# A change to a kernel

A Trainium2 kernel in Tile for eight cores. Each change is traced through the code before it is run; then its result is given, and at the end why.

## The inputs

From the reference program:

~~~python
D_MODEL = 1024
BATCH = 1
SEQ = 512
DEPTH = 2
GRID_W = 64
CTX_LEN = 256
N_MIXERS = 2
N_HEADS = 16
N_KV_HEADS = 4
HEAD_DIM = 64
GROUP = N_HEADS // N_KV_HEADS
Q_WIDTH = N_HEADS * HEAD_DIM
KV_WIDTH = N_KV_HEADS * HEAD_DIM
WINDOW = 128
BLOCK = 128
SPAN = BLOCK + 2 * WINDOW
ROPE_BASE = 10000.0
AXIS_DIM = HEAD_DIM // 2
FOURIER_GROUPS = 4
FOURIER_GROUP_CH = D_MODEL // FOURIER_GROUPS
D_FF = 2816
N_MOD = 9
LN_EPS = 1e-5
ALPHA = (2.0 * DEPTH) ** 0.25
BETA = (8.0 * DEPTH) ** -0.25
NEG_INF = -1e30
N_ATTN_LAYERS = (DEPTH + N_MIXERS - 1) // N_MIXERS
N_FOURIER_LAYERS = (DEPTH + N_MIXERS - 2) // N_MIXERS
kernel_name = "hybrid_window_sink_gqa_fnet_macaron_deepnorm"
_drawn_inputs = setup_float32
def setup_float32(seed: int = 0) -> dict:
    key = jax.random.key(0)
    ks = jax.random.split(key, 16)
    def nrm(k, shape, s):
        return jax.random.normal(k, shape, jnp.float32) * s
    qkv_w = Q_WIDTH + 2 * KV_WIDTH
    return {
        "x": nrm(ks[0], (BATCH, SEQ, D_MODEL), 1.0),
        "c": nrm(ks[1], (BATCH, D_MODEL), 1.0),
        "ctx": nrm(ks[2], (BATCH, CTX_LEN, D_MODEL), 1.0),
        "c_ctx": nrm(ks[3], (D_MODEL,), 1.0),
        "mod_w": nrm(ks[4], (DEPTH, D_MODEL, N_MOD * D_MODEL), D_MODEL ** -0.5),
        "mod_b": nrm(ks[5], (DEPTH, N_MOD * D_MODEL), 0.02),
        "ln_g": 1.0 + nrm(ks[6], (DEPTH, 3, D_MODEL), 0.02),
        "ln_b": nrm(ks[7], (DEPTH, 3, D_MODEL), 0.02),
        "ffn_wi": nrm(ks[8], (DEPTH, 2, D_MODEL, 2 * D_FF), D_MODEL ** -0.5),
        "ffn_wo": nrm(ks[9], (DEPTH, 2, D_FF, D_MODEL), BETA * D_FF ** -0.5),
        "attn_wqkv": nrm(ks[10], (N_ATTN_LAYERS, D_MODEL, qkv_w), D_MODEL ** -0.5),
        "attn_bqkv": nrm(ks[11], (N_ATTN_LAYERS, qkv_w), 0.02),
        "attn_wo": nrm(ks[12], (N_ATTN_LAYERS, Q_WIDTH, D_MODEL), BETA * Q_WIDTH ** -0.5),
        "attn_sink": nrm(ks[13], (N_ATTN_LAYERS, N_HEADS), 1.0),
        "fourier_wo": nrm(ks[14], (N_FOURIER_LAYERS, D_MODEL, D_MODEL), BETA * D_MODEL ** -0.5),
    }
def setup_float32(seed=0):
    import zlib
    import numpy as np
    out = dict(_drawn_inputs(seed))
    spreads = {}
    factors = {'mod_b': 4.112, 'attn_bqkv': 8.0, 'attn_sink': 8.0}
    for name, (base, spread) in spreads.items():
        noise = np.random.default_rng([zlib.crc32(name.encode()), seed]).standard_normal(out[name].shape)
        drawn = base * np.exp(spread * noise) if base else spread * noise
        out[name] = __import__('jax').numpy.asarray(drawn.astype(out[name].dtype))
    for name, factor in factors.items():
        out[name] = (out[name] * factor).astype(out[name].dtype)
    return out
def setup_inputs():
    return {k: jnp.asarray(v).astype(jnp.bfloat16) for k, v in setup_float32(0).items()}
~~~

## The kernel

This version passes the check below. Parts that the changes do not touch are left out, as marked.

~~~python
import math
import ml_dtypes
import numpy as np
import concourse.bass as bass
import concourse.tile as tile
from concourse import mybir
BF = mybir.dt.bfloat16
F32 = mybir.dt.float32
I32 = mybir.dt.int32
ACT = mybir.ActivationFunctionType
ALU = mybir.AluOpType
AX = mybir.AxisListType
ENG = mybir.EngineType
GROUPS = [list(range(8))]
CORES = ("core_a", "core_b", "hbm")
# ... lines 16 to 18 left out
FJ = [(0, 128), (128, 128), (256, 96)]
def input_shard_spec():
    return {
        "c": (None, CORES),
# ... lines 23 to 30 stand in the diff
    ident = np.eye(128, dtype=np.float32)
    row, col = np.arange(128)[:, None], np.arange(128)[None, :]
    upper = np.where(col > row, NEG, 0.0)
    lower = np.where(col < row, NEG, 0.0)
# ... lines 35 to 61 left out
    csl = np.stack([np.cos(a512), -np.sin(a512)], 0) / math.sqrt(512.0)
    csl = csl.reshape(2, 4, 128, 512).transpose(2, 0, 1, 3).reshape(128, 4096).astype(bf)
    return small, rope, csg, csl
def kernel(tc, ins, outs):
# ... lines 66 to 73 left out
    pending = []
    def pump(inst, n=1):
        for _ in range(n):
            if not pending:
                return
            for d in pending.pop(0)():
                tc.add_manual_dep(
                    d.ins, inst.ins.name,
                    mybir.DependencyInfo(mybir.DependencyClass.Sync, mybir.DependencyReason.DATA),
                    reason="spread the loads",
                )
    with (
        tc.sbuf_pool(name="const", bufs=1) as cp,
        tc.sbuf_pool(name="wts", bufs=2) as wp,
        tc.sbuf_pool(name="work", bufs=2) as wk,
        tc.psum_pool(name="psum", bufs=1) as pp,
    ):
        def mm_bank(shape, dt=F32):
# ... lines 92 to 109 stand in the diff
        ):
            sems = list(col.sems)
            def exchange(dst, src, **kw):
                sem = sems.pop(0)
                inc = col.remote_dma_broadcast_einops(dst, src, remote_sem=sem, **kw)
# ... lines 115 to 123 stand in the diff
            m_lo = small[:, 256:384]
            sel = [small[:, 384:512], small[:, 512:640]]
            x_raw = cp.tile([128, 6, 1024], BF, name="x_raw", tag="x_raw")
            vec_raw = cp.tile([96, 3, 128], BF, name="vec_raw")
            nc.sync.dma_start(out=small[:, 0:128], in_=small_d[:, 0:128])
            nc.sync.dma_start(out=x_raw[:, 4, :], in_=ins["ctx"][0, 0:128])
            nc.sync.dma_start(out=x_raw[:, 5, :], in_=ins["ctx"][0, 128:256])
            nc.sync.dma_start(out=vec_raw[0:72, 0, :], in_=ins["mod_b"][0, :].rearrange("(k p) -> k p", p=128))
            pid = nc.sync.partition_id()
            wi_t, wo_t = {}, {}
            def load_ffn(k, l, i):
                si = ins["ffn_wi"][l, i].rearrange("(c p) f -> p c f", p=128)
                so = ins["ffn_wo"][l, i]
# ... lines 137 to 141 left out
                def wo(j0, j1):
                    if k not in wo_t:
                        wo_t[k] = wp.tile([128, 3, 1024], BF, name="wo")
# ... lines 145 to 150 left out
                return parts, [lambda j=j: wo(j, j + 1) for j in range(3)]
            ls_i, ls_o = load_ffn(0, 0, 0)
            def load_mod(l, c0, c1):
                return [nc.sync.dma_start(out=modw[:, c0:c1], in_=ins["mod_w"][l, :, c0:c1])]
            wqkv = cp.tile([128, 8, 256], BF, name="wqkv")
            wsrc = ins["attn_wqkv"][0].rearrange("(c p) f -> p c f", p=128)
# ... lines 157 to 165 stand in the diff
                if not csl_box:
                    csl_box.append(cp.tile([128, 2, 4, 512], BF, name="csl", tag="x_raw"))
                return [nc.sync.dma_start(out=csl_box[0][:, i].rearrange("p b l -> p (b l)"),
                                          in_=csl_d[:, i * 2048:(i + 1) * 2048])]
            def load_attn_small():
                return [
                    nc.sync.dma_start(out=small[:, 128:640], in_=small_d[:, 128:640]),
                    nc.sync.dma_start(out=bqkv[:, 0:1], in_=ab[bass.ds(pid * 128, 128)].unsqueeze(1)),
                    nc.sync.dma_start(out=bqkv[0:64, 1:2], in_=ab[bass.ds((pid // 2) * 64 + 1024, 64)].unsqueeze(1)),
                    nc.sync.dma_start(out=bqkv[64:128, 1:2], in_=ab[bass.ds((pid // 2) * 64 + 1280, 64)].unsqueeze(1)),
                    nc.sync.dma_start(out=sink_b[:], in_=ins["attn_sink"][0:1, bass.ds(pid * 2, 2)].to_broadcast([128, 2])),
                    nc.sync.dma_start(out=rope[:], in_=rope_d[:, :]),
                ]
            def load_kv():
# ... lines 180 to 182 left out
                ]
            def load_q():
                return [nc.sync.dma_start(out=wqkv[:, :, 0:128], in_=wsrc[:, :, bass.ds(pid * 128, 128)])]
# ... lines 186 to 193 stand in the diff
            nc.scalar.activation(sc[:], cc[:], ACT.Silu)
            vecs = cp.tile([128, 3, 96], F32, name="vecs")
            def vec_T(i, rows):
                ps = misc_bank([128, 128], BF)
                nc.tensor.transpose(ps[:, 0:rows], vec_raw[0:rows, i, :], ident[0:rows, 0:rows])
                nc.vector.tensor_copy(vecs[:, i, 0:rows], ps[:, 0:rows])
            modv = [cp.tile([128, 72, 2], F32, name="modv0"), cp.tile([128, 72, 1], F32, name="modv1")]
            def mods_send(l, k0, k1, rx, nv):
                nk = k1 - k0
                ps = misc_bank([128, nk * nv])
                for k in range(nk):
                    nc.tensor.matmul(ps[:, k * nv:(k + 1) * nv], modw[:, (k0 + k) * 128:(k0 + k + 1) * 128],
                                     sc[:, 0:nv], start=True, stop=True)
                tx = cp.tile([128, nk * nv], F32, name=f"mod_tx{l}_{k0}")
                cpy = nc.vector.tensor_copy(tx[:], ps[:])
                exchange(rx[:], tx[:], repeat="R p f -> S p R f")
                return cpy
            def mods_recv(l, k0, k1, rx, nv):
                nk = k1 - k0
                dst = modv[l][:, k0:k1, :]
                red = wk.tile([128, nk * nv], F32, name="mod_red")
                nc.vector.tensor_reduce(red[:], rx[:].rearrange("p r f -> p f r"), axis=AX.X, op=ALU.add)
                nc.vector.tensor_tensor(dst, red[:].rearrange("p (k v) -> p k v", v=nv),
                                        vecs[:, l, k0:k1].unsqueeze(2).to_broadcast([128, nk, nv]), op=ALU.add)
            def modvec(l, j, v=0):
                return modv[l][:, j * 8:(j + 1) * 8, v]
            xT = cp.tile([128, 8, 6, 128], BF, name="xT")
            XA = cp.tile([128, 8, 6, 16], F32, name="XA")
            sc1 = cp.tile([128, 8, 2], F32, name="sc1")
            g_half = cp.tile([128, 8, 2], F32, name="g_half")
            def prep_x(b0):
                for b in (b0, b0 + 1):
                    ps = mm_bank([128, 8, 128], BF)
                    for c in range(8):
                        nc.tensor.transpose(ps[:, c, :], x_raw[:, b, c * 128:(c + 1) * 128], ident)
                    if b % 2:
                        nc.vector.tensor_copy(xT[:, :, b, :], ps[:])
                    else:
                        nc.scalar.copy(xT[:, :, b, :], ps[:])
                for b in (b0, b0 + 1):
                    nc.vector.tensor_scalar(XA[:, :, b, :], xT[:, :, b, bass.ds(pidv * 16, 16)], ALPHA, None, op0=ALU.mult)
            def mod_x(b0, v, eng):
                for c, e in enumerate(eng):
                    o = xT[:, c, b0:b0 + 2, :]
                    if e == "A":
                        nc.scalar.activation(o, o, ACT.Identity, bias=modv[0][:, c, v:v + 1], scale=sc1[:, c, v:v + 1])
# ... lines 240 to 249 stand in the diff
                for f in hooks.get(p, ()):
                    f()
            def reduce_out(n, gate, rs_dst, matmuls, loads, hooks):
                T = 8 * n
                for half in range(2):
                    src = wk.tile([128, 8, 4, n], BF, name="rs_src", tag=f"rs_src{n}", bufs=3)
# ... lines 256 to 262 stand in the diff
            def ffn(wid, rhs, n, gate, rs_dst, hooks={}, loads=4):
                T = 8 * n
                wa, wg = wi_t[wid]
                wo = wo_t[wid]
                hid = wk.tile([128, 3, T], BF, name="hid", tag=f"hid{n}")
                for j, (f0, m) in enumerate(FJ):
                    pg = mm_bank([128, T])
                    for c in range(8):
                        nc.tensor.matmul(pg[0:m, :], wg[:, c, f0:f0 + m], rhs(c), start=c == 0, stop=c == 7)
                    sg = wk.tile([128, T], BF, name="sg", tag=f"sg{n}")
                    nc.scalar.activation(sg[0:m, :], pg[0:m, :], ACT.Silu)
                    run(hooks, f"g{j}")
                    pa = mm_bank([128, T])
                    for c in range(8):
                        nc.tensor.matmul(pa[0:m, :], wa[:, c, f0:f0 + m], rhs(c), start=c == 0, stop=c == 7)
                    run(hooks, f"a{j}")
                    nc.vector.tensor_tensor(hid[0:m, j, :], pa[0:m, :], sg[0:m, :], op=ALU.mult)
                    run(hooks, f"h{j}")
                def matmuls(ps, c):
                    for j, (f0, m) in enumerate(FJ):
# ... lines 283 to 357 stand in the diff
                    hooks.setdefault(p, []).append(f)
                return hooks
            def lnrow(kind, l, i):
                o = (48 if kind == "b" else 0) + (l * 3 + i) * 8
                return vecs[:, 2, o:o + 8]
            def ln_params(l, i, ml, mj, v, nm):
                p = cp.tile([128, 4, 8], F32, name=f"lnp_{nm}")
                g, b = lnrow("g", l, i), lnrow("b", l, i)
                t = wk.tile([128, 8], F32, name="lnp_t")
                nc.vector.tensor_scalar(t[:], modvec(ml, 3 * mj + 1, v), 1.0, None, op0=ALU.add)
                nc.vector.tensor_tensor(p[:, 1], t[:], b, op=ALU.mult)
                nc.vector.scalar_tensor_tensor(p[:, 0], t[:], 0.375, g, op0=ALU.mult, op1=ALU.mult)
                nc.vector.tensor_tensor(p[:, 1], p[:, 1], modvec(ml, 3 * mj, v), op=ALU.add)
                nc.vector.tensor_scalar(p[:, 2], g, 0.375 * ALPHA, None, op0=ALU.mult)
                nc.vector.tensor_scalar(p[:, 3], b, ALPHA, None, op0=ALU.mult)
                return p[:, 0], p[:, 1], p[:, 2], p[:, 3]
            def half_gate(l, j, nm):
                t = cp.tile([128, 8], F32, name=f"gate_{nm}")
                nc.vector.tensor_scalar(t[:], modvec(l, 3 * j + 2), 0.5, None, op0=ALU.mult)
# ... lines 377 to 385 stand in the diff
            def load_x(b):
                return [nc.sync.dma_start(out=x_raw[:, b:b + 2, :],
                                          in_=ins["x"][0, b * 128:b * 128 + 256, :].rearrange("(b p) d -> p b d", p=128))]
            def load_ln():
                return [nc.sync.dma_start(out=vec_raw[0:48, 2, :], in_=ins["ln_g"].rearrange("l i (k p) -> (l i k) p", p=128)),
                        nc.sync.dma_start(out=vec_raw[48:96, 2, :], in_=ins["ln_b"].rearrange("l i (k p) -> (l i k) p", p=128))]
            pending += [ls_i[0], ls_i[1], lambda: load_mod(0, 2048, 3072), ls_i[2], ls_i[3], lambda: load_x(0)] + ls_o
            pump(cpy, len(pending))
            mods_recv(0, 0, 16, mod_rx[0], 2)
# ... lines 395 to 408 stand in the diff
                v = xT[:, :, b0:b0 + 2, :].rearrange("p c b (r t) -> p c r b t", r=8)
                return lambda c: v[:, c]
            def gate_recv():
                mods_recv(0, 16, 24, mod_rx[1], 2)
                nc.vector.tensor_scalar(g_half[:], modv[0][:, 16:24, :], 0.5, None, op0=ALU.mult)
            prm = {}
            def params0():
# ... lines 416 to 436 stand in the diff
            nc.vector.tensor_copy(bq[:, 1:2], bqkv[:, 1:2])
            qT = cp.tile([65, 4, 2, 128], BF, name="qT")
            kT = cp.tile([65, 6, 128], BF, name="kT")
            nc.gpsimd.memset(kT[64:65, :, :], 1.0)
            vt = cp.tile([128, 6, 65], BF, name="vt")
            nc.gpsimd.memset(vt[:, :, 64:65], 1.0)
# ... lines 443 to 452 stand in the diff
                    for c in range(8):
                        nc.tensor.matmul(ps[:], wqkv[:, c, which * 128:(which + 1) * 128], rhs(c), start=c == 0, stop=c == 7)
                    ev = wk.tile([128, nb, 8, 16], BF, name=f"qkv_ev{which}", tag=f"qkv_ev{which}")
                    nc.scalar.activation(ev[:], ps[:].rearrange("p (r b t) -> p b r t", r=8, b=nb), ACT.Identity,
                                         bias=bq[:, which:which + 1], scale=0.125 if which == 0 else 1.0)
                    evs[which] = ev
                for which in evs:
                    ev = evs[which]
                    evf = ev[:].rearrange("p b r t -> p (b r t)")
                    for h in ((0, 1) if which == 0 else (0,)):
                        pr = mm_bank([128, T])
                        nc.tensor.matmul(pr[:], sel[h], evf, start=True, stop=True)
                        dst = qT[0:64, b0:b0 + nb, h, :] if which == 0 else kT[0:64, b0:b0 + nb, :]
                        if b0 >= 4:
                            nc.vector.tensor_copy(dst, pr[0:64, :].rearrange("p (b t) -> p b t", b=nb))
                        else:
                            rt = wk.tile([128, T], BF, name="rt", tag="rt")
                            nc.vector.tensor_tensor(rt[:], pr[:], rope[:, b0 * 128:b0 * 128 + T], op=ALU.mult)
                            nc.vector.tensor_tensor(dst, rt[0:64, :].rearrange("p (b t) -> p b t", b=nb),
                                                    rt[64:128, :].rearrange("p (b t) -> p b t", b=nb), op=ALU.add)
# ... lines 473 to 479 left out
            def scores_max(b):
# ... lines 481 to 500 left out
            def exp_scores(b):
# ... lines 502 to 511 left out
                for i0 in range(0, len(keys), 2):
# ... lines 513 to 522 left out
                    nc.scalar.activation(PT[:, i0:i0 + g].rearrange("p g h q -> p g (h q)"), ps[:, 0:g, :], ACT.Exp)
                nc.scalar.activation(es[:], es[:], ACT.Exp)
                probs[b] = (PT, es)
            def weigh(b):
                PT, es = probs.pop(b)
                keys = keys_of(b)
                po = mm_bank([128, 2, 65])
# ... lines 530 to 532 left out
                den = wk.tile([128, 2], F32, name="den")
                nc.vector.tensor_tensor(den[:], es[:], po[:, :, 64], op=ALU.add)
                nc.vector.reciprocal(den[:], den[:])
                on = wk.tile([128, 2, 64], BF, name="on")
                for h in range(2):
                    nc.vector.tensor_scalar(on[:, h, :], po[:, h, 0:64], den[:, h:h + 1], None, op0=ALU.mult)
                probs[b] = on
            def turn(b):
# ... lines 541 to 561 stand in the diff
            scores_max(1)
            scores_max(2)
            exp_scores(1)
# ... lines 565 to 592 stand in the diff
                        nc.vector.tensor_tensor(h[:, 2 * i:2 * i + 2, d, :].rearrange("p g (c t) -> p g c t", c=2),
# ... lines 594 to 608 stand in the diff
                    ps = mm_bank([128, 256])
                    for c in range(2):
                        nc.tensor.matmul(ps[:], hc[:, c, b, :], csg[:, c, :], start=c == 0, stop=c == 1)
                    if b % 2:
# ... lines 613 to 648 stand in the diff
                    ps = mm_bank([n, 8, 128], BF)
                    for c in range(8):
                        nc.tensor.transpose(ps[:, c, :], h[:, c, :], ident)
# ... lines 652 to 666 stand in the diff
~~~

## The check

Each version is built for the chip and then run in the instruction-level simulator with its race detector on. The run must end, and the outputs must be finite and agree with the reference within bounds. A version can fail by a data race, a semaphore race, a deadlock, NaN or inf, wrong values, a read of memory that it has not written, or a refusal by the build. The simulator fills memory that was never written with NaN and refuses most reads of bytes that still belong to an earlier tile. Tile gives a tile its slot at its first write; tiles of one tag take their slots in the order in which the code first writes them, while other ready work may be reordered; a deadlock over slots is found when the kernel is built.

## Change 1, to the kernel above

~~~diff
--- before.py
+++ after.py
@@ -23,8 +23,6 @@
         "c_ctx": (CORES,),
         "mod_w": (None, CORES, None),
         "ffn_wo": (None, None, CORES, None),
-        "attn_wo": (None, CORES, None),
-        "fourier_wo": (None, CORES, None),
     }
 def _tables():
     bf = ml_dtypes.bfloat16
@@ -92,18 +90,22 @@
             return pp.tile(shape, dt, name="mm", tag="mm", bufs=7)
         def misc_bank(shape, dt=F32):
             return pp.tile(shape, dt, name="misc", tag="misc", bufs=1)
-        chunks = [(0, 2), (2, 2)]
         modw = cp.tile([128, 9216], BF, name="modw")
-        fin = [modw[0:32, 0:8192].rearrange("p (r f) -> p r f", r=8), cp.tile([32, 8, 1024], BF, name="fin_1")[:]]
+        fwo = modw[:, 0:8192].rearrange("p (r f) -> p r f", r=8)
+        awo = cp.tile([128, 8, 1024], BF, name="awo")
+        fin = {0: awo[0:32], 2: awo[32:48], 3: awo[64:80]}
         mod_rx = [cp.tile([128, 8, w], F32, name=f"mod_rx{i}") for i, w in enumerate((32, 16, 96, 72))]
-        rs_buf = {b0: [cp.tile([128, 8, nb * 64], BF, name=f"rs_{b0}_{i}")[:] for i in range(2)] for b0, nb in chunks + [(4, 2)]}
-        ag_buf = {b0: [cp.tile([128, 8, nb * 64], BF, name=f"ag_{b0}_{i}")[:] for i in range(2)] for b0, nb in chunks + [(4, 2)]}
-        fr_buf = {b0: cp.tile([128, 8, nb * 32], BF, name=f"fr_{b0}")[:] for b0, nb in chunks}
-        shared = fin + [t[:] for t in mod_rx]
+        whole, split = [(0, 2), (2, 2)], [(0, 2), (2, 1), (3, 1)]
+        every = [(0, 2), (2, 2), (2, 1), (3, 1), (4, 2)]
+        rs_buf = {k: [cp.tile([128, 8, k[1] * 64], BF, name=f"rs_{k[0]}_{k[1]}_{i}")[:] for i in range(2)] for k in every}
+        ag_buf = {k: [cp.tile([128, 8, k[1] * 64], BF, name=f"ag_{k[0]}_{i}")[:] for i in range(2)] for k in whole + [(4, 2)]}
+        ox_buf = {k: cp.tile([128, 8, k[1] * 16], BF, name=f"ox_{k[0]}")[:] for k in whole}
+        fr_buf = {k: cp.tile([128, 8, k[1] * 32], BF, name=f"fr_{k[0]}")[:] for k in split}
+        shared = list(fin.values()) + [t[:] for t in mod_rx]
         for d in (rs_buf, ag_buf):
             shared += [t for v in d.values() for t in v]
-        shared += list(fr_buf.values())
-        n_ex = 4 + 4 + len(chunks) * 22
+        shared += list(ox_buf.values()) + list(fr_buf.values())
+        n_ex = 54
         with (
             tc.manual_schedule(),
             tc.collective(replica_groups=GROUPS, shared_outs=shared, sems=n_ex) as col,
@@ -115,9 +117,9 @@
                 col.wait_inc(sem, inc, acquire=[dst])
             cc = cp.tile([128, 2], BF, name="cc")
             nc.sync.dma_start(out=modw[:, 0:2048], in_=ins["mod_w"][0, :, 0:2048])
+            nc.scalar.dma_start(out=cc[:, 0:1], in_=ins["c"][0, :].unsqueeze(1))
+            nc.scalar.dma_start(out=cc[:, 1:2], in_=ins["c_ctx"][:].unsqueeze(1))
             nc.scalar.preload_act_table(ACT.Silu)
-            nc.sync.dma_start(out=cc[:, 0:1], in_=ins["c"][0, :].unsqueeze(1))
-            nc.sync.dma_start(out=cc[:, 1:2], in_=ins["c_ctx"][:].unsqueeze(1))
             small = cp.tile([128, 640], BF, name="small")
             ident = small[:, 0:128]
             m_up = small[:, 128:256]
@@ -157,9 +159,7 @@
             bqkv = cp.tile([128, 2], BF, name="bqkv")
             sink_b = cp.tile([128, 2], BF, name="sink_b")
             rope = cp.tile([128, 512], BF, name="rope")
-            awo = cp.tile([128, 1024], BF, name="awo")
             csg = cp.tile([128, 2, 256], BF, name="csg")
-            fwo = cp.tile([128, 1024], BF, name="fwo")
             ab = ins["attn_bqkv"][0]
             csl_box = []
             def load_csl(i):
@@ -186,8 +186,9 @@
             def load_fourier():
                 return [
                     nc.sync.dma_start(out=csg[:].rearrange("p c m -> p (c m)"), in_=csg_d[bass.ds(pid * 128, 128), :]),
-                    nc.sync.dma_start(out=fwo[:], in_=ins["fourier_wo"][0]),
                 ]
+            def load_full(dst, src, r):
+                return [nc.sync.dma_start(out=dst[:, r:r + 4, :], in_=src[r * 128:r * 128 + 512, :].rearrange("(r p) f -> p r f", p=128))]
             ones = cp.tile([128, 128], BF, name="ones")
             nc.vector.memset(ones[:], 1.0 / 1024.0)
             sc = cp.tile([128, 2], BF, name="sc")
@@ -240,10 +241,10 @@
                     else:
                         g = nc.vector if e == "V" else nc.gpsimd
                         g.tensor_scalar(o, o, sc1[:, c, v:v + 1], modv[0][:, c, v:v + 1], op0=ALU.mult, op1=ALU.add)
-            def evac(c, src, ps, gate):
+            def evac(c, src, ps, gate, dve):
                 d = src[:, :, c % 4, :]
                 i = ps.rearrange("p (s t) -> p s t", s=8)
-                if c % 2:
+                if c in dve:
                     return nc.vector.tensor_scalar(d, i, gate[:, c:c + 1], None, op0=ALU.mult)
                 return nc.scalar.activation(d, i, ACT.Identity, scale=gate[:, c:c + 1])
             def run(hooks, p):
@@ -256,7 +257,7 @@
                     for c in range(half * 4, half * 4 + 4):
                         ps = mm_bank([128, T])
                         matmuls(ps, c)
-                        last = evac(c, src, ps[:], gate)
+                        last = evac(c, src, ps[:], gate, (3, 7) if n == 32 else (1, 3, 5, 7))
                         run(hooks, f"d{c}")
                     exchange(rs_dst[half], src[:].rearrange("p s c t -> p s (c t)"), rearrange="R p S f -> S p R f")
                 pump(last, loads)
@@ -283,75 +284,90 @@
                         nc.tensor.matmul(ps[:], wo[0:m, j, c * 128:(c + 1) * 128], hid[0:m, j, :],
                                          start=j == 0, stop=j == 2)
                 reduce_out(n, gate, rs_dst, matmuls, loads, hooks)
-            def proj(wo, rhs_ap, n, gate, rs_dst, loads=2, hooks={}):
-                def matmuls(ps, c):
-                    nc.tensor.matmul(ps[:], wo[:, c * 128:(c + 1) * 128], rhs_ap, start=True, stop=True)
-                reduce_out(n, gate, rs_dst, matmuls, loads, hooks)
-            def layer_norm(rx, n, xa, prm, h_out, keep=True):
+            def sum_up(rx, n, xa):
                 W = 4 * n
-                zz = wk.tile([128, 8, 2, n], BF, name="zz", tag=f"zz{n}")
-                z = zz[:, :, 0, :]
-                box = {}
-                def gather(i):
+                def gather(i, z):
                     r = rx[i]
-                    cs = slice(i * 4, i * 4 + 4)
                     s1 = wk.tile([128, 4, W], BF, name="s1", tag=f"s1{n}")
                     nc.vector.tensor_tensor(s1[:], r[:, 0:4, :], r[:, 4:8, :], op=ALU.add)
                     s2 = wk.tile([128, 2, W], BF, name="s2", tag=f"s2{n}")
                     nc.vector.tensor_tensor(s2[:], s1[:, 0:2, :], s1[:, 2:4, :], op=ALU.add)
                     s3 = wk.tile([128, W], BF, name="s3", tag=f"s3{n}")
                     nc.vector.tensor_tensor(s3[:], s2[:, 0, :], s2[:, 1, :], op=ALU.add)
-                    nc.vector.tensor_tensor(z[:, cs], s3[:].rearrange("p (c t) -> p c t", c=4), xa[:, cs], op=ALU.add)
-                    nc.scalar.activation(zz[:, cs, 1, :], z[:, cs], ACT.Square)
+                    nc.vector.tensor_tensor(z, s3[:].rearrange("p (c t) -> p c t", c=4), xa[:, i * 4:i * 4 + 4], op=ALU.add)
+                return gather
+            def project(wo, rx, n, xa, gate):
+                def gather(i, z):
+                    ps = mm_bank([128, 4, n])
+                    for c in range(4):
+                        o = (i * 4 + c) * 128
+                        for r in range(8):
+                            nc.tensor.matmul(ps[:, c, :], wo[:, r, o:o + 128], rx[:, r, :], start=r == 0, stop=r == 7)
+                    t = wk.tile([128, 4, n], F32, name="gy", tag=f"gy{n}")
+                    cs = slice(i * 4, i * 4 + 4)
+                    nc.vector.tensor_tensor(t[:], ps[:], gate[:, cs].unsqueeze(2).to_broadcast([128, 4, n]), op=ALU.mult)
+                    nc.vector.tensor_tensor(z, t[:], xa[:, cs], op=ALU.add)
+                return gather
+            def layer_norm(fetch, n, xa, prm, h_out, keep=True):
+                zz = wk.tile([128, 8, 2, n], BF, name="zz", tag=f"zz{n}")
+                z = zz[:, :, 0, :]
+                zc = wk.tile([128, 8, n], F32, name="zc", tag=f"zc{n}")
+                zg = wk.tile([128, 8, n], F32, name="zg", tag=f"zg{n}")
+                box = {}
+                H = [slice(0, 4), slice(4, 8)]
+                def row(v, k=4):
+                    return v[:].unsqueeze(1).to_broadcast([128, k, n])
+                def col(v, cs=slice(0, 8)):
+                    return v[:, cs].unsqueeze(2).to_broadcast([128, cs.stop - cs.start, n])
+                def gather(i):
+                    fetch(i, z[:, H[i]])
+                    nc.scalar.activation(zz[:, H[i], 1, :], z[:, H[i]], ACT.Square)
                 def stats():
                     ps = misc_bank([128, 2, n])
                     box["ps"] = ps
                     for c in range(8):
                         nc.tensor.matmul(ps[:], ones[:], zz[:, c], start=c == 0, stop=c == 7)
                 def rdev():
+                    G = prm[0]
                     mu, e2 = box["ps"][:, 0, :], box["ps"][:, 1, :]
-                    v, t, y, m, mr = (wk.tile([128, n], F32, name=f"ln_{k}", tag=f"ln_{k}{n}") for k in "vtymr")
+                    v, t, y, m = (wk.tile([128, n], F32, name=f"ln_{k}", tag=f"ln_{k}{n}") for k in "vtym")
+                    box["y"] = y
                     nc.vector.tensor_copy(m[:], mu)
                     nc.vector.tensor_tensor(t[:], m[:], m[:], op=ALU.mult)
+                    nc.vector.tensor_tensor(zc[:, H[0]], z[:, H[0]], row(m), op=ALU.subtract)
                     nc.vector.scalar_tensor_tensor(v[:], e2, EPS, t[:], op0=ALU.add, op1=ALU.subtract)
+                    nc.vector.tensor_tensor(zc[:, H[1]], z[:, H[1]], row(m), op=ALU.subtract)
                     nc.vector.tensor_scalar(v[:], v[:], EPS, None, op0=ALU.max)
+                    nc.vector.tensor_tensor(zg[:, H[0]], zc[:, H[0]], col(G, H[0]), op=ALU.mult)
                     nc.vector.tensor_scalar(y[:].bitcast(I32), v[:].bitcast(I32), -0.5, 1597463007.0, op0=ALU.mult, op1=ALU.add)
+                    nc.vector.tensor_tensor(zg[:, H[1]], zc[:, H[1]], col(G, H[1]), op=ALU.mult)
                     nc.vector.tensor_tensor(t[:], y[:], y[:], op=ALU.mult)
                     nc.vector.tensor_tensor(t[:], t[:], v[:], op=ALU.mult)
                     nc.vector.scalar_tensor_tensor(t[:], t[:], -10.0 / 3.0, t[:], op0=ALU.add, op1=ALU.mult)
                     nc.vector.scalar_tensor_tensor(y[:], t[:], 5.0, y[:], op0=ALU.add, op1=ALU.mult)
-                    nc.vector.tensor_tensor(mr[:], m[:], y[:], op=ALU.mult)
-                    box["y"], box["mr"] = y, mr
+                    if keep:
+                        nc.gpsimd.tensor_tensor(zc[:], zc[:], col(prm[2]), op=ALU.mult)
                 def apply():
-                    y, mr = box["y"], box["mr"]
-                    G, B, GA, BA = prm
-                    zn = wk.tile([128, 8, n], F32, name="zn", tag=f"zn{n}")
-                    hb = wk.tile([128, 8, n], F32, name="hb", tag=f"hb{n}")
-                    H = [slice(0, 4), slice(4, 8)]
-                    def row(v):
-                        return v[:].unsqueeze(1).to_broadcast([128, 4, n])
-                    def col(v, cs):
-                        return v[:, cs].unsqueeze(2).to_broadcast([128, 4, n])
+                    y = box["y"]
+                    B = prm[1]
                     for cs in H:
-                        nc.vector.tensor_tensor(zn[:, cs], z[:, cs], row(y), op=ALU.mult)
-                    for cs in H:
-                        nc.vector.tensor_tensor(zn[:, cs], zn[:, cs], row(mr), op=ALU.subtract)
-                    for cs in H:
-                        nc.vector.tensor_tensor(hb[:, cs], zn[:, cs], col(G, cs), op=ALU.mult)
+                        nc.vector.tensor_tensor(zg[:, cs], zg[:, cs], row(y), op=ALU.mult)
                     for i, cs in enumerate(H):
-                        h_out(i, hb[:, cs], col(B, cs))
+                        h_out(i, zg[:, cs], col(B, cs))
                     if keep:
-                        for cs in H:
-                            nc.gpsimd.tensor_tensor(zn[:, cs], zn[:, cs], col(GA, cs), op=ALU.mult)
-                            nc.gpsimd.tensor_tensor(xa[:, cs], zn[:, cs], col(BA, cs), op=ALU.add)
+                        nc.gpsimd.tensor_tensor(zc[:], zc[:], row(y, 8), op=ALU.mult)
+                        nc.gpsimd.tensor_tensor(xa, zc[:], col(prm[3]), op=ALU.add)
                 return lambda: gather(0), lambda: gather(1), stats, rdev, apply
-            def ln_ag(b0, nb, prm):
+            def ln_ag(b0, nb, prm, fetch=None):
                 n = nb * 16
+                xa = xa_of(b0, nb)
                 def h_out(i, hb, B):
                     h = wk.tile([128, 4, n], BF, name="h", tag=f"h{n}", bufs=4)
                     nc.vector.tensor_tensor(h[:], hb, B, op=ALU.add)
-                    exchange(ag_buf[b0][i], h[:].rearrange("p c t -> p (c t)"), repeat="R p f -> S p R f")
-                return layer_norm(rs_buf[b0], n, xa_of(b0, nb), prm, h_out)
+                    exchange(ag_buf[b0, nb][i], h[:].rearrange("p c t -> p (c t)"), repeat="R p f -> S p R f")
+                return layer_norm(fetch or sum_up(rs_buf[b0, nb], n, xa), n, xa, prm, h_out)
+            def ln_own(b0, nb, prm, wo, gate):
+                return ln_ag(b0, nb, prm, project(wo, ox_buf[b0, nb], nb * 16, xa_of(b0, nb), gate))
             def hooked(steps, at=("a0", "a0", "a1", "h1", "h2", "d0"), extra={}):
                 hooks = {k: list(v) for k, v in extra.items()}
                 for p, f in zip(at, steps):
@@ -377,9 +393,11 @@
                 return t[:]
             def xa_of(b0, nb):
                 return XA[:, :, b0:b0 + nb, :].rearrange("p c b t -> p c (b t)")
-            def ag_rhs(b0):
-                t = [v.rearrange("p r (c t) -> p c r t", c=4) for v in ag_buf[b0]]
-                return lambda c: t[c // 4][:, c % 4]
+            def ag_rhs(b0, nb, sub=None):
+                t = [v.rearrange("p r (c b t) -> p c r b t", c=4, b=nb) for v in ag_buf[b0, nb]]
+                if sub is None:
+                    return lambda c: t[c // 4][:, c % 4]
+                return lambda c: t[c // 4][:, c % 4, :, sub, :]
             cpy = mods_send(0, 0, 16, mod_rx[0], 2)
             prep_x(4)
             vec_T(0, 72)
@@ -395,14 +413,15 @@
             nc.vector.tensor_scalar(sc1[:], modv[0][:, 8:16, :], 1.0, None, op0=ALU.add)
             mod_x(4, 1, "VAVGVAVV")
             pending += [lambda: load_mod(0, 3072, 6144), lambda: load_mod(0, 6144, 9216), load_ln, lambda: load_x(2)]
-            pending += [load_kv, load_attn_small, load_q, lambda: [nc.sync.dma_start(out=awo[:], in_=ins["attn_wo"][0])],
+            pending += [load_kv, load_attn_small, load_q, lambda: load_full(awo, ins["attn_wo"][0], 0), lambda: load_full(awo, ins["attn_wo"][0], 4),
                         lambda: [nc.sync.dma_start(out=vec_raw[0:72, 1, :], in_=ins["mod_b"][1, :].rearrange("(k p) -> k p", p=128))]]
             pending += [lambda i=i: load_mod(1, i * 2304, (i + 1) * 2304) for i in range(4)]
             for k, l, i in ((1, 0, 1), (2, 1, 0)):
                 for ls in load_ffn(k, l, i):
                     pending += ls
                 if k == 2:
-                    pending += [load_fourier, lambda: load_csl(0), lambda: load_csl(1)]
+                    pending += [load_fourier, lambda: load_csl(0), lambda: load_csl(1),
+                                lambda: load_full(fwo, ins["fourier_wo"][0], 0), lambda: load_full(fwo, ins["fourier_wo"][0], 4)]
             for ls in load_ffn(3, 1, 1):
                 pending += ls
             def rhs0(b0):
@@ -416,21 +435,23 @@
                 mods_recv(0, 24, 72, mod_rx[2], 2)
                 prm["c"] = ln_params(0, 0, 0, 1, 1, "c")
                 prm["f1"] = ln_params(0, 0, 0, 1, 0, "f1")
-            ffn(0, rhs0(4), 32, g_half[:, :, 1], rs_buf[4], {
-                "a0": [lambda: mods_send(0, 16, 24, mod_rx[1], 2)],
-                "a1": [gate_recv], "h1": [lambda: prep_x(0)], "h2": [lambda: mod_x(0, 0, "VAVGVAVG")]}, loads=4)
-            ffn(0, rhs0(0), 32, g_half[:, :, 0], rs_buf[0], {
-                "a1": [lambda: mods_send(0, 24, 72, mod_rx[2], 2), lambda: vec_T(2, 96)],
+            def gate_send():
+                pump(mods_send(0, 16, 24, mod_rx[1], 2), 4)
+            ffn(0, rhs0(4), 32, g_half[:, :, 1], rs_buf[4, 2], {
+                "a0": [gate_send],
+                "a1": [gate_recv], "h1": [lambda: prep_x(0)], "h2": [lambda: mod_x(0, 0, "VAVGVAVG")]}, loads=2)
+            C = []
+            def ln_c(i):
+                if i == 0:
+                    C.extend(ln_ag(4, 2, prm["c"]))
+                C[i]()
+            ffn(0, rhs0(0), 32, g_half[:, :, 0], rs_buf[0, 2], {
                 "h0": [lambda: prep_x(2)], "h1": [lambda: mod_x(2, 0, "AGAGAGAV")],
-                "d3": [params0]}, loads=5)
-            late = {}
-            def mk(nm, b0, p):
-                late[nm] = ln_ag(b0, 2, prm[p])
-            mk("c", 4, "c")
-            mk("a", 0, "f1")
-            C, A = late["c"], late["a"]
-            ffn(0, rhs0(2), 32, g_half[:, :, 0], rs_buf[2], {
-                "g0": [C[0], C[1]], "a0": [C[2]], "h0": [C[3], C[4]],
+                "a2": [lambda: mods_send(0, 24, 72, mod_rx[2], 2), lambda: vec_T(2, 96)],
+                "d3": [params0, lambda: ln_c(0)], "d4": [lambda: ln_c(1)], "d5": [lambda: ln_c(2)]}, loads=5)
+            A = ln_ag(0, 2, prm["f1"])
+            ffn(0, rhs0(2), 32, g_half[:, :, 0], rs_buf[2, 2], {
+                "g0": [lambda: ln_c(3), lambda: ln_c(4)],
                 "h1": [A[0], A[1]], "a2": [A[2]], "h2": [A[3], A[4]]}, loads=4)
             bq = cp.tile([128, 2], F32, name="bq")
             nc.vector.tensor_scalar(bq[:, 0:1], bqkv[:, 0:1], 0.125, None, op0=ALU.mult)
@@ -443,10 +464,10 @@
             negms = [cp.tile([128, 2, 65], BF, name=f"negm{b}") for b in range(4)]
             for t in negms:
                 nc.gpsimd.memset(t[:], 0.0)
-            oT = cp.tile([128, 4, 128], BF, name="oT")
+            oT = {k: cp.tile([128, 8, k[1], 16], BF, name=f"oT_{k[0]}") for k in whole}
             def qkv(b0, nb):
                 n, T = nb * 16, nb * 128
-                rhs = ag_rhs(b0)
+                rhs = ag_rhs(b0, nb)
                 evs = {}
                 for which in ((1, 0) if b0 < 4 else (1,)):
                     ps = mm_bank([128, T])
@@ -541,21 +562,23 @@
                 on = probs.pop(b)
                 pt = misc_bank([128, 128], BF)
                 nc.tensor.transpose(pt[:], on[:].rearrange("p h d -> p (h d)"), ident)
-                pump(nc.vector.tensor_copy(oT[:, b, :], pt[:]))
-            def oT_rhs(b0, nb):
-                return oT[:, b0:b0 + nb, :].rearrange("p b (r t) -> p r b t", r=8)
+                k = whole[b // 2]
+                pump(nc.vector.tensor_copy(oT[k][:, :, b % 2, :], pt[:].rearrange("p (r t) -> p r t", r=8)), 3)
+                if b % 2:
+                    exchange(ox_buf[k], oT[k][:].rearrange("p r b t -> p r (b t)"), rearrange="R p S f -> S p R f")
             lnb = ln_ag(2, 2, prm["f1"])
+            nc.scalar.preload_act_table(ACT.Exp)
             qkv(4, 2)
             lnb[0]()
+            qkv(0, 2)
             lnb[1]()
-            qkv(0, 2)
+            scores_max(0)
             lnb[2]()
+            vec_T(1, 72)
             lnb[3]()
             lnb[4]()
-            scores_max(0)
-            vec_T(1, 72)
+            exp_scores(0)
             mods_send(1, 0, 72, mod_rx[3], 1)
-            exp_scores(0)
             weigh(0)
             turn(0)
             qkv(2, 2)
@@ -565,28 +588,32 @@
             weigh(1)
             exp_scores(2)
             turn(1)
+            prm["at"] = ln_params(0, 1, 0, 2, 0, "at")
             gate_a = modvec(0, 5)
-            proj(awo, oT_rhs(0, 2), 32, gate_a, rs_buf[0])
+            lna = ln_own(0, 2, prm["at"], awo, gate_a)
             scores_max(3)
             weigh(2)
+            lna[0]()
+            lna[1]()
             exp_scores(3)
+            nc.scalar.preload_act_table(ACT.Silu)
             turn(2)
-            mods_recv(1, 0, 72, mod_rx[3], 1)
-            prm["at"] = ln_params(0, 1, 0, 2, 0, "at")
+            lna[2]()
+            lna[3]()
+            lna[4]()
             weigh(3)
             turn(3)
-            lna = ln_ag(0, 2, prm["at"])
-            proj(awo, oT_rhs(2, 2), 32, gate_a, rs_buf[2])
-            for f in lna:
-                f()
+            lnb = ln_own(2, 2, prm["at"], awo, gate_a)
+            mods_recv(1, 0, 72, mod_rx[3], 1)
             gate = half_gate(0, 2, "f2")
             prm["f2"] = ln_params(0, 2, 1, 0, 0, "f2")
             gate1 = half_gate(1, 0, "g1")
             prm["g1"] = ln_params(1, 0, 1, 1, 0, "g1")
-            ffn(1, ag_rhs(0), 32, gate, rs_buf[0], hooked(ln_ag(2, 2, prm["at"])))
-            ffn(1, ag_rhs(2), 32, gate, rs_buf[2], hooked(ln_ag(0, 2, prm["f2"])))
+            ffn(1, ag_rhs(0, 2), 32, gate, rs_buf[0, 2], hooked(lnb))
+            ffn(1, ag_rhs(2, 2), 32, gate, rs_buf[2, 2], hooked(ln_ag(0, 2, prm["f2"])))
             def ln_fr(b0, nb):
                 n = nb * 16
+                xa = xa_of(b0, nb)
                 h = wk.tile([128, 4, 2, 2 * n], BF, name="hf", tag=f"hf{n}")
                 def h_out(i, hb, B):
                     for d in range(2):
@@ -594,15 +621,17 @@
                                                 hb.rearrange("p (g c) t -> p g c t", g=2),
                                                 B.rearrange("p (g c) t -> p g c t", g=2), op=ALU.add)
                     if i == 1:
-                        exchange(fr_buf[b0], h[:].rearrange("p g d f -> p (g d) f"), rearrange="R p S f -> S p R f")
-                return layer_norm(rs_buf[b0], n, xa_of(b0, nb), prm["g1"], h_out)
-            ffn(2, ag_rhs(0), 32, gate1, rs_buf[0], hooked(ln_ag(2, 2, prm["f2"])))
-            ffn(2, ag_rhs(2), 32, gate1, rs_buf[2], hooked(ln_fr(0, 2)), loads=5)
+                        exchange(fr_buf[b0, nb], h[:].rearrange("p g d f -> p (g d) f"), rearrange="R p S f -> S p R f")
+                return layer_norm(sum_up(rs_buf[b0, nb], n, xa), n, xa, prm["g1"], h_out)
+            small_at = ("g0", "a0", "a1", "h1", "h2")
+            ffn(2, ag_rhs(0, 2), 32, gate1, rs_buf[0, 2], hooked(ln_ag(2, 2, prm["f2"])), loads=4)
+            ffn(2, ag_rhs(2, 2, 0), 16, gate1, rs_buf[2, 1], hooked(ln_fr(0, 2)), loads=3)
+            ffn(2, ag_rhs(2, 2, 1), 16, gate1, rs_buf[3, 1], hooked(ln_fr(2, 1)), loads=3)
             csl = csl_box[0]
             AB = cp.tile([128, 4, 256], BF, name="AB")
             def dft_ch(b0, nb):
-                fr = fr_buf[b0].rearrange("p r (c b t) -> p c b r t", c=2, b=nb)
-                hc = wk.tile([128, 2, nb, 128], BF, name="hc")
+                fr = fr_buf[b0, nb].rearrange("p r (c b t) -> p c b r t", c=2, b=nb)
+                hc = wk.tile([128, 2, nb, 128], BF, name="hc", tag=f"hc{nb}", bufs=1 + (nb == 1))
                 nc.vector.tensor_copy(hc[:, 0].rearrange("p b (r t) -> p b r t", r=8), fr[:, 0])
                 nc.scalar.copy(hc[:, 1].rearrange("p b (r t) -> p b r t", r=8), fr[:, 1])
                 for b in range(nb):
@@ -613,36 +642,49 @@
                         nc.vector.tensor_copy(AB[:, b0 + b, :], ps[:])
                     else:
                         nc.scalar.copy(AB[:, b0 + b, :], ps[:])
-            lnf = ln_fr(2, 2)
+            f_ps = {}
+            def dft_seq(b0, blocks):
+                if b0 not in f_ps:
+                    f_ps[b0] = mm_bank([128, 256])
+                for b in blocks:
+                    for t in range(2):
+                        nc.tensor.matmul(f_ps[b0][:], AB[:, b, t * 128:(t + 1) * 128], csl[:, t, b, b0 * 128:b0 * 128 + 256],
+                                         start=b == 0 and t == 0, stop=b == 3 and t == 1)
+            fT = {k: cp.tile([128, 8, k[1], 16], BF, name=f"fT_{k[0]}") for k in whole}
+            def f_send(k):
+                for b in range(k[1]):
+                    src = f_ps[k[0]][:, b * 128:(b + 1) * 128].rearrange("p (r t) -> p r t", r=8)
+                    nc.vector.tensor_copy(fT[k][:, :, b, :], src)
+                exchange(ox_buf[k], fT[k][:].rearrange("p r b t -> p r (b t)"), rearrange="R p S f -> S p R f")
+            lnf = ln_fr(3, 1)
+            dft_ch(0, 2)
             lnf[0]()
             lnf[1]()
-            dft_ch(0, 2)
+            dft_ch(2, 1)
             lnf[2]()
+            dft_seq(0, (0, 1, 2))
+            dft_seq(2, (0, 1, 2))
             lnf[3]()
             lnf[4]()
             prm["fo"] = ln_params(1, 1, 1, 2, 0, "fo")
-            dft_ch(2, 2)
             gate = modvec(1, 5)
             gate2 = half_gate(1, 2, "g2")
-            fT = cp.tile([128, 4, 128], BF, name="fT")
-            for half in range(2):
-                ps = mm_bank([128, 256])
-                for i in range(8):
-                    b, t = i // 2, i % 2
-                    nc.tensor.matmul(ps[:], AB[:, b, t * 128:(t + 1) * 128], csl[:, t, b, half * 256:(half + 1) * 256],
-                                     start=i == 0, stop=i == 7)
-                nc.vector.tensor_copy(fT[:, half * 2:half * 2 + 2, :], ps[:].rearrange("p (b t) -> p b t", b=2))
-            for half in range(2):
-                proj(fwo, fT[:, half * 2:half * 2 + 2, :].rearrange("p b (r t) -> p r b t", r=8), 32, gate,
-                     rs_buf[half * 2], loads=4)
-            for f in ln_ag(0, 2, prm["fo"]):
-                f()
             gl = cp.tile([128, 8], F32, name="gl")
             nc.vector.tensor_scalar(gl[:], lnrow("g", 1, 2), 0.375, None, op0=ALU.mult)
             gl, bl = gl[:], lnrow("b", 1, 2)
+            dft_ch(3, 1)
+            dft_seq(0, (3,))
+            f_send((0, 2))
+            dft_seq(2, (3,))
+            f_send((2, 2))
+            lna = ln_own(0, 2, prm["fo"], fwo, gate)
+            lnb = ln_own(2, 2, prm["fo"], fwo, gate)
+            for f in lna:
+                f()
             def ln_out(b0, nb):
                 n = nb * 16
-                h = wk.tile([128, 8, n], BF, name="ho", tag=f"ho{n}")
+                xa = xa_of(b0, nb)
+                h = wk.tile([128, 8, n], BF, name="ho", tag=f"ho{n}", bufs=1 + (n == 16))
                 def h_out(i, hb, B):
                     nc.vector.tensor_tensor(h[:, i * 4:i * 4 + 4], hb, B, op=ALU.add)
                 def send():
@@ -652,15 +694,17 @@
                     o = wk.tile([n, 1024], BF, name="o_row", tag=f"o_row{n}", bufs=1)
                     nc.vector.tensor_copy(o[:, 0:512], ps[:, 0:4, :].rearrange("p c d -> p (c d)"))
                     nc.scalar.copy(o[:, 512:1024], ps[:, 4:8, :].rearrange("p c d -> p (c d)"))
-                    fin_t = fin[b0 // 2]
-                    exchange(fin_t[0:n], o[:], repeat="R p f -> S p R f")
+                    exchange(fin[b0], o[:], repeat="R p f -> S p R f")
                     for b in range(nb):
                         nc.sync.dma_start(
                             out=out[0, (b0 + b) * 128:(b0 + b + 1) * 128, :].rearrange("(r t) d -> t r d", r=8),
-                            in_=fin_t[b * 16:(b + 1) * 16])
-                return (*layer_norm(rs_buf[b0], n, xa_of(b0, nb), (gl, bl, None, None), h_out, keep=False), send)
-            ffn(3, ag_rhs(0), 32, gate2, rs_buf[0], hooked(ln_ag(2, 2, prm["fo"])))
-            ffn(3, ag_rhs(2), 32, gate2, rs_buf[2], hooked(ln_out(0, 2), ("a0", "a0", "a1", "h1", "h2", "d7")))
-            for f in ln_out(2, 2):
+                            in_=fin[b0][b * 16:(b + 1) * 16])
+                return (*layer_norm(sum_up(rs_buf[b0, nb], n, xa), n, xa, (gl, bl, None, None), h_out, keep=False), send)
+            at = ("a0", "a0", "a1", "h1", "h2", "d7")
+            ffn(3, ag_rhs(0, 2), 32, gate2, rs_buf[0, 2], hooked(lnb))
+            ffn(3, ag_rhs(2, 2, 0), 16, gate2, rs_buf[2, 1], hooked(ln_out(0, 2), at))
+            ffn(3, ag_rhs(2, 2, 1), 16, gate2, rs_buf[3, 1], hooked(ln_out(2, 1), at))
+            for f in ln_out(3, 1):
                 f()
             assert not pending, len(pending)
+            assert not sems, len(sems)
~~~

### Trace

1. The diff in order.
- Shard spec: drops `attn_wo` and `fourier_wo`, so both arrive whole.
- Buffers: `fwo` becomes a view of `modw`; `awo` is [128,8,1024] and carries `fin`; `rs_buf`, `ag_buf`, `fr_buf` are keyed by (b0, nb); `ox_buf` is new; `n_ex = 54`.
- The `cc` loads move to the scalar queue; `load_full` is added.
- `evac` takes a set `dve`; `proj` gives way to `project`; `layer_norm` uses `zc` and `zg`.
- `ag_rhs` gains `sub`; the `pending` lists and pump counts change.
- The attention order changes: `scores_max(0)`, `lnb[2]`, `vec_T(1, 72)`, `lnb[3]`.
- `turn` sends to `ox_buf`; the last two FFNs split blocks 2 and 3; `dft_seq` keeps two mm banks; `fin` is keyed 0, 2, 3.

2. Do the semaphores match `n_ex`? `mods_send` takes 4. `ffn(0)` three times takes 6, reaching 10. The c, f1 and f1 norms take 6, reaching 16. `turn(1)` and `turn(3)` reach 18. The two own-projection norms take 4, reaching 22. `ffn(1)` twice reaches 26, and the f2 norms 30. `ffn(2)` three times reaches 36, `ln_fr` three times 39, `f_send` twice 41, the fo norms 45, `ffn(3)` three times 51, `fin` three times 54. This equals 54 and satisfies `assert not sems`.

3. Does a load overwrite `modw` before its last reader? `pending` holds 40 entries after the first drain: four, then six to `mod_b`, entries 11 to 14 for layer 1's `mod_w`, 15 to 28 for two FFNs, 29 to 33 for Fourier, csl and `fwo`, 34 to 40 for the last FFN. `pump(last, loads)` runs once per `reduce_out`. `gate_send` pops 4, so `load_ln` and `load_x(2)` precede `vec_T(2, 96)` and `prep_x(2)`. Cumulative pops are 6, 11, 15 after the three `ffn(0)` calls. Entry 11 follows `mods_send(0, 24, 72, ...)` at "a2"; all four layer 1 pieces precede `mods_send(1, ...)`. The turns pop 12, reaching 27; `ffn(1)` twice reaches 35, so `fwo` is loaded after layer 1's modulation matmuls. `ffn(2)` pops 10 and empties the list. The reuse closes.

4. Are the projections indexed correctly? `load_full` puts row r*128+p at `dst[p, r]`, and `ox_buf[p, r]` holds source core r's 128 channels. For i=1, c=3 the columns start at 896. Each column group runs r=0..7 with `start` at 0 and `stop` at 7, completing before the next group starts in that bank. The Trainium skill's PSUM page says a first matmul clears bits over the bank, not data, so finished columns survive. `gate[:, cs]` and `xa[:, cs]` both have 4 entries. The values agree.

5. Is the new norm equivalent? `zc = z - mu`, `zg = zc*G`, then times `y`, plus B. For keep, `zc*GA*y+BA` runs on gpsimd, all in SBUF. `zg` reads `zc` earlier in the code than gpsimd overwrites it, so Tile orders the pair. `keep=False` skips `prm[2]`. The algebra closes.

6. Does `fin` on `awo` collide with a peer's reads? A `fin` send needs reductions from every core's `ffn(3)`, whose inputs come after every core's attention projections. The chain passes through the exchanges' waits. `awo[32:48]` and `awo[64:80]` hold the 16-row pieces; each output DMA reads the 16 rows received.

7. Do the split blocks hold? `ag_rhs(2, 2, 0)` yields 8x16=128 columns, matching T for n=16. `rs_buf[2, 1]` has width 64 = 4*16. `dft_seq` starts at b=0,t=0 and stops at b=3,t=1; `dft_ch(3, 1)` precedes block 3. Two `f_ps` banks out of 7 leave five for the rest.

8. Space: 16-column work tiles add about 15 KiB including the three `rs_src16` buffers, while `ho` and `hc` at full width drop to one buffer. Adding the visible tiles stays below the usable 208 KiB, but score tiles and the FFN `wi` weight tiles sit in left-out lines, so the total cannot be formed; no verdict rests on it.

9. What happens to the single misc bank? `misc_bank` gives `tag="misc", bufs=1`. `lnb[2]` is `stats`: `ps = misc_bank([128, 2, n])`, `box["ps"] = ps`, eight matmuls into it. Its last readers are in `rdev`, i.e. `lnb[3]`: `tensor_copy(m[:], mu)` and the `scalar_tensor_tensor(v[:], e2, ...)`. Between them now stands `vec_T(1, 72)`, which takes another misc tile, transposes into it on TensorE, and copies with `nc.vector.tensor_copy(vecs[:, i, 0:rows], ps[:, 0:rows])`. Before the change `lnb[2]`, `lnb[3]`, `lnb[4]` stood together.

10. Can the order resolve? The transpose needs the only slot, freed when `rdev` has read `mu` and `e2`. In code order the vector engine reaches `vec_T`'s copy before `rdev`; that copy waits for the transpose. So: transpose waits on `rdev`, `rdev` stands behind the copy, copy waits on the transpose. The Trainium skill's TensorE page gives VectorE a strict FIFO, so nothing at run time lets `rdev` pass. Only hoisting `rdev` above the copy at build time would break the cycle, and the block is under `tc.manual_schedule()`, which points to the written order.

11. Is the pattern elsewhere? `ln_c(2)` at "d5" and `ln_c(3)` at the next "g0" have no misc tile between. Norms placed by `hooked` put stats at "a1" and `rdev` at "h1", and norm A puts them at "a2" and "h2", with none between. `lna[2]` and `lna[3]` are adjacent; `lnf[2]` and `lnf[3]` enclose only `dft_seq`, which uses mm. The attention site is the only crossing.

12. Counts, loads, indices and norm algebra close. The misc slot crossing at `vec_T(1, 72)` is met at build on every schedule that keeps the written vector order; the remaining doubt is reordering of `rdev`. The forecast is a slot deadlock found by the build.

Verdict before the run: it deadlocks (chance of passing: 27 in 100).

### Result

The version deadlocked.

~~~text
concourse.bass_interp.DeadlockException: Deadlock detected!
Tile misc_984 (needed by I-985, InstMatmult from kernel.py::199) is waiting for a slot of tag 'misc' (without tag= or offset=, a tile's tag is its name) of pool 'psum' (bufs=1); all of that tag's slots are held by misc_975.
If the tiles on a line above must be live at the same time, raise bufs= for their tag or give some of them another tag.
Core 0, ins I-986, InstTensorCopy from kernel.py::200 deadlocked waiting for instruction I-985, InstMatmult from kernel.py::199 to complete in instruction I-986
Core 0, ins I-991, InstTensorCopy from kernel.py::335 deadlocked waiting for instruction I-986, InstTensorCopy from kernel.py::200 to start in instruction I-991
Core 0, ins I-992, InstTensorTensor from kernel.py::336 deadlocked waiting for instruction I-991, InstTensorCopy from kernel.py::335 to complete in instruction I-992
Core 0, ins I-993, InstTensorTensor from kernel.py::337 deadlocked waiting for instruction I-991, InstTensorCopy from kernel.py::335 to complete in instruction I-993
Core 0, ins I-993, InstTensorTensor from kernel.py::337 deadlocked waiting for instruction I-992, InstTensorTensor from kernel.py::336 to start in instruction I-993
Core 0, ins I-994, InstTensorScalarPtr from kernel.py::338 deadlocked waiting for instruction I-992, InstTensorTensor from kernel.py::336 to complete in instruction I-994
Core 0, ins I-994, InstTensorScalarPtr from kernel.py::338 deadlocked waiting for instruction I-993, InstTensorTensor from kernel.py::337 to start in instruction I-994
Core 0, ins I-994, InstTensorScalarPtr from kernel.py::338 deadlocked waiting for instruction I-991, InstTensorCopy from kernel.py::335 to start in instruction I-994
Core 0, ins I-995, InstTensorTensor from kernel.py::339 deadlocked waiting for instruction I-991, InstTensorCopy from kernel.py::335 to complete in instruction I-995
Core 0, ins I-995, InstTensorTensor from kernel.py::339 dead
~~~

## Trying a fix

Steps 9 and 10 found this fault. misc_984 is the tile of vec_T(1, 72), needed by the transpose I-985; misc_975, the one slot's holder, is the tile of lnb[2], which I-991 reads in lnb[3] and which starts only after the copy I-986. A repair has to take vec_T(1, 72) out from between lnb[2] and lnb[3].

~~~diff
--- before.py
+++ after.py
@@ -574,6 +574,6 @@
             lnb[1]()
             scores_max(0)
+            vec_T(1, 72)
             lnb[2]()
-            vec_T(1, 72)
             lnb[3]()
             lnb[4]()
~~~

With vec_T(1, 72) ahead of lnb[2](), its copy frees the misc slot before the statistics take it, and nothing asks for a misc tile until rdev has read them. Its mod_b load is entry 10 of the pending list, and 15 are popped by then, so the data is there. The semaphore count stays at 54. What remains is a second fault behind the deadlock: score lines left out, or a race over the reused modw and awo. Chance of passing: 77 in 100.

The patched version passed the check.

The patched version passed, so the cycle is gone, and neither the space total nor a race over `modw` or `awo` fails the check; it was not run on a chip. The patch cures the fault. It gives up only the place of `vec_T(1, 72)` between `lnb[2]()` and `lnb[3]()`. The text before the run said that a repair has to move `vec_T(1, 72)`; that is too strict, since the message names two others, another tag for one of the two tiles or a higher `bufs=`. With 7 `mm` slots and 1 `misc` slot all 8 PSUM banks are taken, so a second `misc` slot would cost an `mm` slot. Neither was run. No other printed place has the slip.

## Why change 1 failed

A new tile of a tag waits until a slot of that tag is free, and under `tc.manual_schedule()` a copy that stands later in the written order of its engine may not start before the one ahead of it. The message shows both rules. Before the change `vec_T(1, 72)` stood after `lnb[4]()`, so `rdev` had read the statistics before another misc tile was asked for.

The build stops while the instructions are being ordered, so no program exists and nothing reaches a chip.

The trace in hindsight. Steps 9 and 10 decided it. Step 10's open doubt, whether `rdev` could be hoisted above the copy, is settled: the message makes its first copy wait for the copy of `vec_T` to start. The step's appeal to VectorE's run-time FIFO was not what decided; the build's ordering was.

Step 3's count of 40 entries holds: after the first drain the list gets 4, 6, 4, 14, 5 and 7, if each `load_ffn` gives 4 parts and 3 `wo` pieces; the parts count rests on left-out lines. Its words "`ffn(2)` pops 10" are loose: after 15, 27 and 35 pops only 5 entries remain, and `pump` returns once the list is empty.

Step 8 left the space total unformed; the patched version's pass shows that the tiles fit, and that the remaining data paths hold in the simulator.

To carry over. When calls are reordered under a manual schedule, check for each tag that no new tile of that tag finds every slot held by tiles whose last reads stand, on their engines, behind work that waits for the new tile. With `bufs=1` a single such tile is enough.
